# A change to a kernel

A Trainium2 kernel in raw Bass for eight cores. Each change is traced through the code before it is run; then its result is given, and at the end why.

## The inputs

From the reference program:

~~~python
D_MODEL = 2048
BATCH = 8
SEQ = 2048
DEPTH = 1
GRID_W = 64
Q_BLOCK = 128
A_HEADS = 8
A_HEAD_DIM = 64
A_V_DIM = 2 * A_HEAD_DIM
A_WIDTH = A_HEADS * A_V_DIM
B_HEADS = 8
B_KV_HEADS = 2
B_GROUP = B_HEADS // B_KV_HEADS
B_HEAD_DIM = 128
B_WIDTH = B_HEADS * B_HEAD_DIM
ROPE_SECTION = B_HEAD_DIM // 2
ROPE_THETA = 10000.0
N_BRANCHES = 2
IN_SIZES = (
    A_HEADS * 2 * A_HEAD_DIM,
    A_HEADS * 2 * A_HEAD_DIM,
    A_WIDTH,
    A_WIDTH,
    B_HEADS * B_HEAD_DIM,
    B_KV_HEADS * B_HEAD_DIM,
    B_KV_HEADS * B_HEAD_DIM,
    B_WIDTH,
    N_BRANCHES * D_MODEL,
)
IN_COLS = sum(IN_SIZES)
NORM_EPS = 1e-6
def setup_inputs(seed: int = 0) -> dict:
    key = jax.random.key(seed)
    ks = jax.random.split(key, 16)
    f32 = jnp.float32
    def gain(k, n):
        return (jnp.ones((DEPTH, n), f32) + 0.01 * jax.random.normal(k, (DEPTH, n), f32))
    return {
        "x": jax.random.normal(ks[0], (BATCH, SEQ, D_MODEL), f32),
        "norm_g": gain(ks[1], D_MODEL),
        "w_in": jax.random.normal(ks[2], (DEPTH, D_MODEL, IN_COLS), f32) * D_MODEL ** -0.5,
        "a_lambda_q1": 0.1 * jax.random.normal(ks[3], (DEPTH, A_HEAD_DIM), f32),
        "a_lambda_k1": 0.1 * jax.random.normal(ks[4], (DEPTH, A_HEAD_DIM), f32),
        "a_lambda_q2": 0.1 * jax.random.normal(ks[5], (DEPTH, A_HEAD_DIM), f32),
        "a_lambda_k2": 0.1 * jax.random.normal(ks[6], (DEPTH, A_HEAD_DIM), f32),
        "a_subln_g": gain(ks[7], A_V_DIM),
        "b_qnorm_g": gain(ks[8], B_HEAD_DIM),
        "b_knorm_g": gain(ks[9], B_HEAD_DIM),
        "w_proj_a": jax.random.normal(ks[10], (DEPTH, A_WIDTH, D_MODEL), f32) * A_WIDTH ** -0.5,
        "w_proj_b": jax.random.normal(ks[11], (DEPTH, B_WIDTH, D_MODEL), f32) * B_WIDTH ** -0.5,
        "w_out": jax.random.normal(ks[12], (DEPTH, D_MODEL, D_MODEL), f32) * D_MODEL ** -0.5,
        "final_g": jnp.ones((D_MODEL,), f32) + 0.01 * jax.random.normal(ks[13], (D_MODEL,), f32),
    }
~~~

## The kernel

This version passes the check below. Parts that the changes do not touch are left out, as marked.

~~~python
import math
from contextlib import ExitStack
import numpy as np
import concourse.bass as bass
import concourse.mybir as mybir
from concourse.bass_utils import run_bass_kernel_spmd
F32 = mybir.dt.float32
BF16 = mybir.dt.bfloat16
U8 = mybir.dt.uint8
AF = mybir.ActivationFunctionType
ALU = mybir.AluOpType
AX = mybir.AxisListType
S = 2048
D = 2048
KC = 16
NB = 16
BS = 512
# ... lines 18 to 20 left out
GRID_W = 64
NROW = BS // GRID_W
LAM_INIT = 0.8 - 0.6 * math.exp(0.0)
# ... lines 24 to 35 stand in the diff
    def __init__(self, sems, known):
        self.sems = sems
        self.total = {}
        self.value = {}
        self.known = known
    def up(self, name, key, by=1):
        self.total[name] = self.total.get(name, 0) + by
        self.value[(name, key)] = self.total[name]
        return self.sems[name], by
    def of(self, name, key):
        return self.sems[name], (self.known[(name, key)] if self.known else 1)
class Eng:
    def __init__(self, eng):
        self.eng = eng
        self.seen = {}
    def wait_ge(self, sem, value):
        if self.seen.get(id(sem), 0) < value:
            self.seen[id(sem)] = value
            self.eng.wait_ge(sem, value)
def fill_order():
    out = []
    for h in range(8):
        k, q = ("k", "q") if h < 7 else ("kB", "qB")
# ... lines 59 to 67 stand in the diff
        row = [("qB", h, 2), ("pv", J - 2), ("gB", h, 0), ("pv", J - 1), ("qB", h, 3), ("pv", J), ("gB", h, 1),
# ... lines 69 to 78 stand in the diff
T_ACT = {"g": 1.86, "gB": 1.86, "kB": 0.6, "qB": 0.6, "n": 0.8, "r": 1.25}
# ... lines 80 to 85 stand in the diff
    order = fill_order()
    for hh, head in enumerate(order):
        branch, h = ("A", hh) if hh < 8 else ("B", hh - 8)
        units = 64 if branch == "A" else 32
# ... lines 90 to 96 stand in the diff
        for u in range(units):
            i = len(rows)
# ... lines 99 to 105 stand in the diff
                                       hh < 7 and (u == units - 1 or pe + T_MM / 2 < total_pe * act / total_act)):
                x, k = steps[at]
                pe += width(x) * T_MM
# ... lines 109 to 111 left out
                else:
                    mine.append((x, k, k + 1))
# ... lines 114 to 119 left out
            assert at == len(steps) or u < units - 1
            parts.append(mine)
    return rows, parts, done, aux
ROWS, PARTS, DONE, AUX = rows_of_program()
NR = len(ROWS)
DONE_ROW = {x: i for i, names in enumerate(DONE) for x in names}
def tile_of(i):
    br, h, u = ROWS[i]
# ... lines 128 to 133 stand in the diff
    out = []
    for nb in range(NB):
        out += [("v0", nb), ("vb", nb)]
        if nb >= 4:
            out.append(("v1", nb - 4))
        if nb in (7, 9, 11, 15):
            out.append(("k", 0, (7, 9, 11, 15).index(nb)))
        if nb in (8, 10, 12):
            out.append(("q", 0, (8, 10, 12).index(nb)))
    return out + [("v1", nb) for nb in range(12, 16)]
def place_banks():
    bank, before = {}, {}
    last = {4: None, 5: None, 6: None}
    free = {4: 0.0, 5: 0.0, 6: 0.0}
# ... lines 148 to 166 stand in the diff
    kp, n = {0: None, 1: None}, 0
    for i in range(NR):
        for x in DONE[i]:
            if x[0] == "pv" and x[1] < 64:
# ... lines 171 to 177 stand in the diff
                E_BEFORE[x], e = e, x
        for a in AUX[i]:
            if a[0] == "n" or a[1][0] == "kB":
# ... lines 181 to 188 left out
    for half in range(2):
# ... lines 190 to 192 left out
WORDER = weight_order()
WSLOT = {k: i % NW for i, k in enumerate(WORDER)}
N_RING = len([k for k in WORDER if k[0] not in ("ga", "gb", "yz")])
def program(nc, known):
    def din(name, shape):
        return nc.dram_tensor(name, list(shape), F32, kind="ExternalInput").ap()
# ... lines 199 to 208 left out
    cid_d = din("cident", [128, 512])
# ... lines 210 to 216 left out
    up, of = C.up, C.of
    def sb(name, cols, dt=BF16):
        return nc.alloc_sbuf_tensor(name, [128, cols], dt).ap()
    U = [sb("u0", KC * 1024), sb("u1", KC * 1024)]
    U3 = [u.rearrange("p (k s) -> p k s", k=KC) for u in U]
    VR = sb("vr", 9 * 2048)
# ... lines 223 to 233 left out
    CID = sb("cid", 512)
    PCOL = sb("pcol_s", 3, F32)
    ROPE = sb("rope", 256, F32)
    SMALL = sb("small", 64, F32)
    SSQ = sb("ssq", 64, F32)
    ident, ones, swapm, dcorr = (CID[:, i * 128:(i + 1) * 128] for i in range(4))
# ... lines 240 to 244 left out
    SUMS, RCP = SMALL[:, 8:10], SMALL[:, 10:12]
    def asum(T, m, half):
        c = 16 + 4 * (T % 4) + 2 * m + half
        return SMALL[:, c:c + 1]
    def rq(h, t, n=1):
        c = 32 + 16 * (h % 2) + t
        return SMALL[:, c:c + n]
    KX = [[KXR[:, (2 * b + m) * 2048:(2 * b + m + 1) * 2048] for m in range(2)] for b in range(2)]
# ... lines 253 to 258 stand in the diff
    RA = TMP[:, 2048:4096].bitcast(F32)
    SQ = TMP[:, 4096:5120].bitcast(BF16)
    RS = TMP[:, 5120:7168].bitcast(F32)
# ... lines 262 to 264 left out
    kT = [KX[0][0], VR[:, 8 * 2048:9 * 2048]]
    WKB1 = P2[0].rearrange("p (k c) -> p k c", k=KC)
    oag = [VR[:, h * 2048:(h + 1) * 2048] for h in range(8)]
    obg = [KX[0][1], KX[1][0], KX[1][1], QX[1], KX[0][0], VB[:, 0:2048], P2[0], P2[1]]
# ... lines 269 to 274 stand in the diff
    WV = [[w.rearrange("p (k c) -> p k c", k=8) for w in ws] for ws in WV]
    WVB = TMP[:, 0:8192].bitcast(BF16).rearrange("p (k c) -> p k c", k=KC)
    mT0 = [WTR[:, c * 1024:(c + 1) * 1024] for c in range(12)] + [P1S[:, c * 1024:(c + 1) * 1024] for c in range(4)]
    sa = [TMP[:, i * 4096:i * 4096 + 2048].bitcast(F32) for i in range(2)]
    sbt = [TMP[:, i * 4096 + 2048:i * 4096 + 4096].bitcast(F32) for i in range(2)]
    WO = [[P1[2], P1S[:, 6144:8192], QX[0], VB[:, 2048:4096]],
          [VR[:, i * 2048:(i + 1) * 2048] for i in range(4)],
          [VR[:, i * 2048:(i + 1) * 2048] for i in range(4, 8)],
# ... lines 283 to 287 left out
    JK = VR[:, 8 * 2048:8 * 2048 + BS]
    PSA = nc.alloc_psum_tensor("psA", [128, 2048], F32).ap()
    PSB = nc.alloc_psum_tensor("psB", [128, 2048], F32).ap()
# ... lines 291 to 296 stand in the diff
        t0 = ts * 128 % 1024
        return (mT0[kc] if ts < 8 else U3[0][:, kc, :])[:, t0:t0 + 128]
    OUT = [(ts, ob) for ob in range(4) for ts in range(LEAD)] + [(ts, ob) for ts in range(LEAD, NB) for ob in range(4)]
    def tensor_program(eng):
        pe = Eng(eng)
        def wait_bank(x):
            b = BEFORE[x]
            if b is None:
                return
            if b[0] in ("v0", "vb"):
                pe.wait_ge(*of("ve", b))
            elif b[0] == "v1":
                pe.wait_ge(*of("vd", b))
            elif b[0] in ("k", "q"):
                pe.wait_ge(*of("kv", b))
            elif b[0] in ("g", "gB"):
                pe.wait_ge(*of("sg", b))
            elif b[0] in ("kB", "qB"):
# ... lines 315 to 320 stand in the diff
                pe.wait_ge(*of("sw", b[1]))
        def project(x, lo, hi):
            key = (x[0], x[1])
            if lo == 0:
                wait_bank(x)
                if key == ("kB", 1):
                    pe.wait_ge(*of("dwx", 0))
                else:
                    pe.wait_ge(*of("dw%d" % WSLOT[key], key))
            w = WKB1 if key == ("kB", 1) else W4[:, WSLOT[key]]
            for kc in range(lo, hi):
                r = eng.matmul(PS[BANK[x]][:, :], lhsT=w[:, kc, :], rhs=u_tokens(kc, x[2] * BS, BS),
# ... lines 333 to 350 stand in the diff
                v = VR4[:, J // 8 + 1, kb, :] if J < 64 else VB4[:, (J - 64) // 32, kb, :]
# ... lines 352 to 358 stand in the diff
            elif x[0] == "vb":
                pe.wait_ge(*of("dvb", 0))
                values(x, lambda kc: WVB[:, kc, :], 256)
            elif x[0] == "v1":
# ... lines 363 to 370 stand in the diff
        pe.wait_ge(*of("dcid", 0))
        def scores_a(i):
            T, m, half = tile_of(i)
            h, t = T // 16, T % 16
            if i >= 2:
                pe.wait_ge(*of("ex", i - 2))
            if h:
                pe.wait_ge(*of("dk1", (1, 32)))
            pe.wait_ge(*of("kv", ("k", h, 3)))
            pe.wait_ge(*of("kv", ("q", h, t // 4)))
# ... lines 381 to 396 left out
        def scores_b(i):
            T, m, half = tile_of(i)
            h, t = (T - 128) // 16, T % 16
            gk = h // 4
            pe.wait_ge(*of("ex", i - 2))
            pe.wait_ge(*of("ro", ("kB", gk, 3)))
            pe.wait_ge(*of("ro", ("qB", h, t // 4)))
# ... lines 404 to 407 left out
        def sums(kind, x):
            wait_bank((kind, x))
            if kind == "n":
                pe.wait_ge(*of("qd", x))
                eng.matmul(PS[BANK[("n", x)]][:, 0:256], lhsT=ones, rhs=SQ[:, 0:256], start=True, stop=True).then_inc(*up("nr", ("n", x)))
            else:
                pe.wait_ge(*of("sq", x))
                if x[0] == "qB":
                    for j in range(4):
                        eng.matmul(PS[BANK[("r", x)]][:, j:j + 1], lhsT=SQ[:, j * 128:(j + 1) * 128], rhs=ones[:, 0:1],
                                   start=True, stop=True)
                else:
                    eng.matmul(PS[BANK[("r", x)]][:, :], lhsT=ones, rhs=SQ, start=True, stop=True)
# ... lines 421 to 426 stand in the diff
            else:
                scores_b(i)
            for x, lo, hi in PARTS[i]:
                if x[0] == "pv":
                    weights_by_values(x[1], lo, hi)
                else:
# ... lines 433 to 438 stand in the diff
            key = (x, half, c)
            if n >= 2:
                pe.wait_ge(*of("gt", (n - 2, x)))
            pe.wait_ge(*of("dw%d" % WSLOT[key], key))
            for kc in range(KC):
                r = eng.matmul(PS[j][:, :], lhsT=W4[:, WSLOT[key], kc, :], rhs=u_tokens(kc, half * 1024 + tb * BS, BS),
                               start=(kc == 0), stop=(kc == KC - 1))
            r.then_inc(*up("pj", (x, n)))
        def branch(n, x):
            half, c, tb = n // 32, n // 2 % 16, n % 2
            j = (0 if n % 2 else 4) + (2 if x == "y" else 3)
            key = ("yz", half, c)
            src, k0 = (oag, 0) if x == "y" else (obg, 8)
            t0 = half * 1024 + tb * BS
            if n >= 2:
                pe.wait_ge(*of("mm", (n - 2, x)))
            if x == "y":
                pe.wait_ge(*of("ep", 63))
            else:
                pe.wait_ge(*of("oc", 127))
            pe.wait_ge(*of("dw%d" % WSLOT[key], key))
            for kc in range(8):
                r = eng.matmul(PS[j][:, :], lhsT=W4[:, WSLOT[key], k0 + kc, :], rhs=src[kc][:, t0:t0 + BS],
                               start=(kc == 0), stop=(kc == 7))
            r.then_inc(*up("pj", (x, n)))
        for j in (4, 5, 6):
            b = BANK_LAST[j]
            if b[0] in ("g", "gB"):
                pe.wait_ge(*of("sg", b))
            elif b[0] in ("n", "r"):
# ... lines 469 to 480 stand in the diff
        for n in range(64):
            if n >= 2:
# ... lines 483 to 486 left out
        for g, (ts, ob) in enumerate(OUT):
            if g < 8:
                pe.wait_ge(*of("mg", 62 + g // 4))
                pe.wait_ge(*of("gt", (62 + g // 4, "gb")))
            else:
                pe.wait_ge(*of("ad", g - 8))
            pe.wait_ge(*of("dwo%d" % ob, 3 if ob == 0 else 0))
            if ts >= 8:
                pe.wait_ge(*of("mg", 63))
# ... lines 496 to 499 left out
    def scalar_program(eng):
        act = Eng(eng)
        act.wait_ge(*of("sm", "prod"))
        eng.activation(out=ev, in_=prod, func=AF.Exp).then_inc(*up("nm", "ev"))
        def norm_x(nb):
            ss, ln, rr = (SSQ[:, k * NB + nb:k * NB + nb + 1] for k in range(3))
# ... lines 506 to 519 stand in the diff
            eng.activation(out=VR4[:, 1:5, nb, :], in_=PS[BANK[("v0", nb)]].rearrange("p (s d) -> p s d", s=4),
                           func=AF.Copy).then_inc(*up("ve", ("v0", nb)))
            act.wait_ge(*of("pj", ("vb", nb)))
            eng.activation(out=VB4[:, :, nb, :], in_=PS[BANK[("vb", nb)]][:, 0:256].rearrange("p (s d) -> p s d", s=2),
                           func=AF.Copy).then_inc(*up("ve", ("vb", nb)))
        def exp_row(i):
# ... lines 526 to 540 stand in the diff
                           accum_out=asum(T, m, half)).then_inc(*up("ex", i))
        def silu_exp(x):
            act.wait_ge(*of("pj", x))
            if E_BEFORE[x] is not None:
                act.wait_ge(*of("sg", E_BEFORE[x]))
            eng.activation(out=EM, in_=PS[BANK[x]][:, :], func=AF.Exp, scale=-1.0).then_inc(*up("em", (x, 0)))
# ... lines 547 to 549 left out
            eng.activation(out=EM, in_=EM, func=AF.Exp, scale=-1.0).then_inc(*up("em", x))
        def square(x):
            act.wait_ge(*of("pj", x))
            act.wait_ge(*of("kp", x))
            if SQ_BEFORE[("r", x)] is not None:
                act.wait_ge(*of("nr", SQ_BEFORE[("r", x)]))
            eng.activation(out=SQ, in_=PS[BANK[x]][:, :], func=AF.Square).then_inc(*up("sq", x))
        def rsqrt_queries(x):
            r4 = rq(x[1], 4 * x[2], 4)
            act.wait_ge(*of("nr", ("r", x)))
            eng.activation(out=r4, in_=PS[BANK[("r", x)]][:, 0:4], func=AF.Ln, bias=128 * EPS).then_inc(*up("ln", ("r", x)))
            act.wait_ge(*of("ln", ("r", x)))
            eng.activation(out=r4, in_=r4, func=AF.Exp, scale=-0.5).then_inc(*up("rs", ("r", x)))
# ... lines 563 to 599 left out
        for g, (ts, ob) in enumerate(OUT):
# ... lines 601 to 607 left out
            eng.activation(out=JK, in_=t[:, ob * BS:(ob + 1) * BS], func=AF.Square, accum_out=ss4[:, ob:ob + 1]).then_inc(*up("fn", g))
            if ob == 3:
                ss, ln, rr = (SSQ[:, 32 + 3 * (ts % 8) + k:33 + 3 * (ts % 8) + k] for k in range(3))
                if ts >= 8:
                    act.wait_ge(*of("rd", ts - 8))
                act.wait_ge(*of("fn", g))
                eng.activation(out=JK[:, 0:4], in_=ss4, func=AF.Copy, accum_out=ss).then_inc(*up("fn", ("ss", ts)))
                act.wait_ge(*of("fn", ("ss", ts)))
                eng.activation(out=ln, in_=ss, func=AF.Ln, scale=1.0 / D, bias=EPS).then_inc(*up("fn", ("ln", ts)))
                act.wait_ge(*of("fn", ("ln", ts)))
                eng.activation(out=rr, in_=ln, func=AF.Exp, scale=-0.5).then_inc(*up("fn", ("rr", ts)))
    def vector_program(eng):
# ... lines 620 to 622 left out
        eng.tensor_tensor(out=LPROD, in0=LAMV[:, 0:128], in1=LAMV[:, 128:256], op=ALU.mult).then_inc(*up("sm", "lprod"))
        dve.wait_ge(*of("sm", "lprod"))
        eng.reduce_sum(out=prod, in_=LPROD.rearrange("p (a b) -> p a b", a=2), axis=AX.X).then_inc(*up("sm", "prod"))
        dve.wait_ge(*of("nm", "ev"))
        eng.tensor_tensor(out=lam, in0=SMALL[:, 2:3], in1=SMALL[:, 3:4], op=ALU.subtract).then_inc(*up("sm", "lam"))
        dve.wait_ge(*of("sm", "lam"))
        eng.tensor_scalar(out=neglam, in0=lam, scalar1=LAM_INIT, scalar2=-1.0, op0=ALU.add, op1=ALU.mult).then_inc(*up("sm", "neglam"))
        eng.tensor_scalar(out=sub08, in0=sub_col, scalar1=1.0 - LAM_INIT, scalar2=None, op0=ALU.mult).then_inc(*up("sm", "sub08"))
        def scale_x(nb):
            dve.wait_ge(*of("dng", 0))
# ... lines 633 to 639 stand in the diff
            dve.wait_ge(*of("pj", ("v1", nb)))
            eng.tensor_copy(out=VR4[:, 5:9, nb, :],
                            in_=PS[BANK[("v1", nb)]].rearrange("p (s d) -> p s d", s=4)).then_inc(*up("vd", ("v1", nb)))
        def keys_out(x):
            _, h, tb = x
# ... lines 645 to 649 left out
            r.then_inc(*up("kv", x))
        def queries_out(x):
            _, h, tb = x
            dve.wait_ge(*of("pj", x))
            if h:
                dve.wait_ge(*of("sc", last_row((h - 1) * 16 + 4 * tb + 3)))
            for m in range(2):
# ... lines 657 to 665 stand in the diff
                values_out(nb - 4)
            if nb in (7, 9, 11, 15):
                keys_out(("k", 0, (7, 9, 11, 15).index(nb)))
            if nb in (8, 10, 12):
                queries_out(("q", 0, (8, 10, 12).index(nb)))
        for nb in range(12, 16):
            values_out(nb)
        dve.wait_ge(*of("sm", "sub08"))
        def normalise_a(T):
# ... lines 675 to 677 left out
            dve.wait_ge(*of("ex", i))
            eng.tensor_tensor(out=SUMS, in0=s4[:, :, 0], in1=s4[:, :, 1], op=ALU.add).then_inc(*up("ns", (T, 0)))
            dve.wait_ge(*of("ns", (T, 0)))
            eng.reciprocal(out=RCP, in_=SUMS).then_inc(*up("ns", (T, 1)))
            dve.wait_ge(*of("ns", (T, 1)))
            eng.tensor_scalar(out=P2[T % 2], in0=P2[T % 2], scalar1=RCP[:, 1:2], scalar2=neglam, op0=ALU.mult,
                              op1=ALU.mult).then_inc(*up("ns", (T, 2)))
            eng.tensor_scalar(out=P1[T % 3], in0=P1[T % 3], scalar1=RCP[:, 0:1], scalar2=None, op0=ALU.mult).then_inc(*up("ns", (T, 3)))
            dve.wait_ge(*of("ns", (T, 3)))
            eng.tensor_tensor(out=P1[T % 3], in0=P1[T % 3], in1=P2[T % 2], op=ALU.add).then_inc(*up("wn", T))
        def normalise_b(T):
            i = last_row(T)
            a0 = 16 + 4 * (T % 4)
            dve.wait_ge(*of("ex", i))
            eng.tensor_tensor(out=SUMS[:, 0:1], in0=SMALL[:, a0:a0 + 1], in1=SMALL[:, a0 + 1:a0 + 2], op=ALU.add).then_inc(*up("ns", (T, 0)))
# ... lines 693 to 699 stand in the diff
            if J:
                dve.wait_ge(*of("ep", J - 1))
            eng.tensor_copy(out=OT, in_=PS[7][:, 0:256]).then_inc(*up("oc", J))
            dve.wait_ge(*of("oc", J))
            if b is not None:
                dve.wait_ge(*of("nr", b))
            eng.tensor_tensor(out=SQ[:, 0:256], in0=OT, in1=OT, op=ALU.mult).then_inc(*up("qd", J))
        def output_a2(J):
            h, j = J // 8, J % 8
            dve.wait_ge(*of("rs", ("n", J)))
            dve.wait_ge(*of("sg", ("g", h, j // 2)))
            dve.wait_ge(*of("oc", J))
            eng.tensor_tensor(out=OT, in0=OT, in1=RS[:, 0:256], op=ALU.mult).then_inc(*up("rp", ("A", J)))
            dve.wait_ge(*of("rp", ("A", J)))
            eng.scalar_tensor_tensor(out=oag[h][:, j * 256:(j + 1) * 256], in0=OT, scalar=sub08,
                                     in1=SG[j // 2][:, j % 2 * 256:j % 2 * 256 + 256], op0=ALU.mult,
                                     op1=ALU.mult).then_inc(*up("ep", J))
        def output_b(J):
            h, j = (J - 64) // 8, J % 8
            dve.wait_ge(*of("pv", J))
# ... lines 720 to 725 stand in the diff
        def gain_times(x):
            dve.wait_ge(*of("pj", x))
            if KP_BEFORE[x] is not None:
                dve.wait_ge(*of("nr", ("r", KP_BEFORE[x])))
            eng.tensor_scalar(out=KP[KP_SLOT[x]], in0=PS[BANK[x]][:, :], scalar1=gains[x[0]], scalar2=None, op0=ALU.mult).then_inc(*up("kp", x))
        def rope(x):
            kind, h, tb = x
            dst = kT[h] if kind == "kB" else qT
# ... lines 734 to 737 left out
            dve.wait_ge(*of("kp", x))
            for half in range(2):
# ... lines 740 to 746 left out
                eng.tensor_tensor(out=ps[p_, :].rearrange("p (a b) -> p a b", b=64),
                                  in0=ps[p_, :].rearrange("p (a b) -> p a b", b=64), in1=st,
                                  op=ALU.mult).then_inc(*up("rp", (x, 1 + 2 * half)))
                eng.tensor_tensor(out=RA[p_, :].rearrange("p (a b) -> p a b", b=64),
                                  in0=KP[KP_SLOT[x]][p_, :].rearrange("p (a b) -> p a b", b=64), in1=ct,
                                  op=ALU.mult).then_inc(*up("rp", (x, 2 + 2 * half)))
            dve.wait_ge(*of("rp", (x, 4)))
            if kind == "qB":
                dve.wait_ge(*of("sc", last_row((112 if h == 0 else 128 + (h - 1) * 16) + 4 * tb + 3)))
                eng.tensor_tensor(out=dst[:, tb * BS:(tb + 1) * BS], in0=RA, in1=ps, op=ALU.add).then_inc(*up("ro", x))
                return
            eng.tensor_tensor(out=RA, in0=RA, in1=ps, op=ALU.add).then_inc(*up("sw", x))
            dve.wait_ge(*of("sw", x))
# ... lines 760 to 762 left out
            eng.tensor_tensor(out=dst[:, tb * BS:(tb + 1) * BS], in0=RA, in1=RS, op=ALU.mult).then_inc(*up("ro", x))
        def first_after(i):
            for x in DONE[i]:
                if x[0] == "k":
                    keys_out(x)
                elif x[0] == "q":
                    queries_out(x)
                elif x[0] in ("kB", "qB"):
# ... lines 771 to 777 stand in the diff
                if x[0] in ("g", "gB"):
                    silu_end(x)
            for kind, x in AUX[i]:
                if kind == "n":
                    output_a2(x)
# ... lines 783 to 788 stand in the diff
                first_after(i - 1)
            T = tile_of(i)[0]
            if i == last_row(T):
                if T < 128:
# ... lines 793 to 802 stand in the diff
            j = 0 if n % 2 else 4
            dve.wait_ge(*of("gt", (n, "ga")))
            dve.wait_ge(*of("pj", ("y", n)))
            eng.tensor_tensor(out=sa[n % 2], in0=PS[j + 2][:, :], in1=sa[n % 2], op=ALU.mult).then_inc(*up("mm", (n, "y")))
            dve.wait_ge(*of("gt", (n, "gb")))
            dve.wait_ge(*of("pj", ("z", n)))
            eng.tensor_tensor(out=sbt[n % 2], in0=PS[j + 3][:, :], in1=sbt[n % 2], op=ALU.mult).then_inc(*up("mm", (n, "z")))
            dve.wait_ge(*of("mm", (n, "z")))
            dst = (mT0[c] if half == 0 else U3[0][:, c, :])[:, tb * BS:(tb + 1) * BS]
            eng.tensor_tensor(out=dst, in0=sa[n % 2], in1=sbt[n % 2], op=ALU.add).then_inc(*up("mg", n))
        def finish_tile(ts):
# ... lines 814 to 817 left out
            for half in range(2):
                c_ = slice(half * 1024, half * 1024 + 1024)
                r = eng.scalar_tensor_tensor(out=t[:, c_], in0=t[:, c_], scalar=rr, in1=FG[:, c_], op0=ALU.mult, op1=ALU.mult)
                r.then_inc(*up("rd", (ts, 0) if half == 0 else ts))
        for g, (ts, ob) in enumerate(OUT):
# ... lines 823 to 825 left out
            eng.tensor_tensor(out=t[:, ob * BS:(ob + 1) * BS], in0=PS[(g + 4) % 8][:, :], in1=t[:, ob * BS:(ob + 1) * BS],
                              op=ALU.add).then_inc(*up("ad", g))
# ... lines 828 to 830 left out
    def gpsimd_program(eng):
        pool = Eng(eng)
        def ring(i):
            key = WORDER[i]
            slot = i % NW
            if i in (2, 3):
                pool.wait_ge(*of("pj", ("v0", NB - 1)))
# ... lines 838 to 845 left out
            elif key[0] in ("ga", "gb"):
                src = win_d[CHUNK[key[0]] + key[2]]
            else:
                src = win_d[CHUNK[key[0]] + key[1]]
            eng.dma_start(out=WR[:, slot * 2048:(slot + 1) * 2048], in_=src).then_inc(*up("dw%d" % slot, key, 16))
        def values_weights(hf, q):
            src = wv_d[hf][:, q * 2048:(q + 1) * 2048].rearrange("p (k c) -> p k c", k=4)
            eng.dma_start(out=WV[hf][q // 2][:, q % 2 * 4:q % 2 * 4 + 4, :], in_=src).then_inc(*up("dv%d" % hf, q, 16))
# ... lines 854 to 859 stand in the diff
        for q in range(4):
            pool.wait_ge(*of("xb", q))
            values_weights(1, q)
        pool.wait_ge(*of("xb", 4))
# ... lines 864 to 870 stand in the diff
        pool.wait_ge(*of("mz", ("k", 1)))
        for m in range(2):
            positions(QX[m], qaug_d, "daug", ("q", m))
# ... lines 874 to 876 left out
        pool.wait_ge(*of("pj", ("v1", NB - 1)))
        for m in range(2):
            eng.memset(KX[1][m][64:128, :], 0.0).then_inc(*up("mz", ("k1", m)))
        pool.wait_ge(*of("mz", ("k1", 1)))
        for m in range(2):
            positions(KX[1][m], kaug_d, "dk1", m)
        for i in range(4, len(WORDER)):
            ring(i)
            if WORDER[i] == ("gB", 0):
                pool.wait_ge(*of("wn", 127))
                eng.dma_start(out=P2[0], in_=win_d[CHUNK["kB"] + 1]).then_inc(*up("dwx", 0, 16))
# ... lines 888 to 892 left out
        eng.dma_start(out=VR[:, 0:8192], in_=wout_d[1]).then_inc(*up("dwo1", 0, 16))
        eng.dma_start(out=VR[:, 8192:16384], in_=wout_d[2]).then_inc(*up("dwo2", 0, 16))
        eng.dma_start(out=KXR, in_=wout_d[3]).then_inc(*up("dwo3", 0, 16))
    def sync_program(eng):
        sp = Eng(eng)
        eng.dma_start(out=PCOL[:, :], in_=pcol_d[:, :]).then_inc(*up("dc0", 0, 16))
        eng.dma_start(out=LAMV, in_=lamv_d[:, :]).then_inc(*up("dc1", 0, 16))
        eng.dma_start(out=xs[0], in_=x_d[0:128, :]).then_inc(*up("dx0", 0, 16))
        eng.dma_start(out=NG, in_=ng_d[:, :]).then_inc(*up("dng", 0, 16))
# ... lines 902 to 920 stand in the diff
        for ts in range(4):
            x_tile(ts)
        sp.wait_ge(*of("pj", ("z", 63)))
        for ts in range(4, NX):
            x_tile(ts)
        sp.wait_ge(*of("mg", 63))
        eng.dma_start(out=FG, in_=fg_d[:, :]).then_inc(*up("dfg", 0, 16))
        for ts in range(NB):
            rows_ = slice(ts * 128, (ts + 1) * 128)
            if ts == NB - 1:
                sp.wait_ge(*of("rd", (ts, 0)))
                eng.dma_start(out=out_d[rows_, 0:1024], in_=xh[ts % NX][:, 0:1024]).then_inc(*up("do%d" % (ts % NX), (ts, 0), 16))
                sp.wait_ge(*of("rd", ts))
                eng.dma_start(out=out_d[rows_, 1024:2048], in_=xh[ts % NX][:, 1024:2048]).then_inc(*up("dlast", 0, 16))
                continue
            sp.wait_ge(*of("rd", ts))
            eng.dma_start(out=out_d[rows_, :], in_=xh[ts % NX]).then_inc(*up("do%d" % (ts % NX), ts, 16))
            if ts + NX < NB:
                sp.wait_ge(*of("do%d" % (ts % NX), ts))
                x_tile(ts + NX)
        for ts in range(NB - NX, NB - 1):
            sp.wait_ge(*of("do%d" % (ts % NX), ts))
        sp.wait_ge(*of("do%d" % ((NB - 1) % NX), (NB - 1, 0)))
        sp.wait_ge(*of("dlast", 0))
# ... lines 945 to 958 left out
def make_consts(S):
    ident = np.eye(128, dtype=np.float32)
# ... lines 961 to 973 left out
    rows = np.arange(32, dtype=np.float32)
# ... lines 975 to 1024 left out
def kernel(x, norm_g, w_in, a_lambda_q1, a_lambda_k1, a_lambda_q2, a_lambda_k2, a_subln_g, b_qnorm_g,
           b_knorm_g, w_proj_a, w_proj_b, w_out, final_g):
    x = np.asarray(x)
    B, S, _ = x.shape
# ... lines 1029 to 1036 left out
~~~

## The check

Each version is built for the chip and then run in the instruction-level simulator with its race detector on. The run must end, and the outputs must be finite and agree with the reference within bounds. A version can fail by a data race, a semaphore race, a deadlock, NaN or inf, wrong values, a read of memory that it has not written, or a refusal by the build. The simulator fills memory that was never written with NaN and refuses most reads of bytes that still belong to an earlier tile.

## Change 1, to the kernel above

~~~diff
--- before.py
+++ after.py
@@ -24,12 +24,13 @@
 NW = 4
 NX = 7
 LEAD = 7
+T_TR = 0.63
 CHUNK = {"q": 0, "k": 8, "g": 16, "qB": 24, "kB": 32, "gB": 34, "ga": 42, "gb": 58}
 SEMS = ("pj", "sc", "pv", "nr", "ot",
         "nm", "ve", "ex", "em", "sq", "ln", "rs", "gt", "fn",
-        "sm", "xb", "vd", "kv", "ns", "wn", "sg", "oc", "qd", "ep", "kp", "rp", "sw", "ro", "mm", "mg", "ad", "rd", "mz",
+        "sm", "xb", "vd", "kv", "ns", "wn", "sg", "oc", "qd", "ep", "kp", "rp", "sw", "ro", "mm", "mg", "ad", "rd", "mz", "xt", "ud", "ua",
         "dc0", "dc1", "dng", "drope", "dcid", "dv0", "dv1", "dvb", "daug", "dk1", "dwx", "dfg", "dlast",
-        "dt0", "dt1", "dt2") \
+        "tr", "tv") \
     + tuple(f"dw{i}" for i in range(NW)) + tuple(f"dx{i}" for i in range(NX)) + tuple(f"do{i}" for i in range(NX)) \
     + tuple(f"dwo{i}" for i in range(4))
 class Counts:
@@ -59,9 +60,11 @@
         n = h + 1 if h < 7 else 0
         prev = [("pv", 8 * (h - 1) + j) if h else None for j in (6, 7)]
         pv = [("pv", 8 * h + j) for j in range(6)]
-        row = [("q", h, 3), prev[0], (k, n, 0), prev[1], ("g", h, 0), (k, n, 1), pv[0], (k, n, 2), pv[1],
-                    ("g", h, 1), pv[2], (k, n, 3), pv[3], (q, n, 0), ("g", h, 2), pv[4], (q, n, 1), pv[5],
-                    (q, n, 2), ("g", h, 3)]
+        late = [(q, n, 0), pv[3]] if h < 7 else [pv[3], (q, n, 0)]
+        last = [(q, n, 2), pv[5]] if h < 7 else [pv[5], (q, n, 2)]
+        row = [("q", h, 3), prev[0], (k, n, 0), ("g", h, 0), prev[1], (k, n, 1), pv[0], (k, n, 2), pv[1],
+                    ("g", h, 1), pv[2], (k, n, 3), *late, ("g", h, 2), pv[4], (q, n, 1),
+                    *last, ("g", h, 3)]
         out.append([x for x in row if x != ("qB", 0, 2)])
     for h in range(8):
         J = 64 + 8 * h
@@ -69,10 +72,12 @@
                ("pv", J + 1), ("qB", h + 1, 0), ("pv", J + 2), ("gB", h, 2), ("pv", J + 3), ("qB", h + 1, 1),
                ("pv", J + 4), ("gB", h, 3), ("pv", J + 5)]
         if h == 0:
-            row[3], row[4] = row[4], row[3]
-        if h in (1, 2):
-            row.insert(3, ("kB", 1, 2 * h - 2))
-            row.insert(8, ("kB", 1, 2 * h - 1))
+            row = [("pv", 62), ("qB", 0, 2), ("gB", 0, 0), ("pv", 63), ("qB", 0, 3), ("pv", 64), ("gB", 0, 1),
+                   ("qB", 1, 0), ("pv", 65), ("gB", 0, 2), ("pv", 66), ("kB", 1, 0), ("pv", 67), ("qB", 1, 1), ("pv", 68),
+                   ("gB", 0, 3), ("pv", 69)]
+        elif h < 4:
+            row = [x for k in range(0, 16, 2) for x in ((row[k], row[k - 1]) if k else (row[0],))] + [row[15]]
+            row.insert(8, ("kB", 1, h))
         out.append([x for x in row if x[0] != "qB" or x[1] < 8])
     return [[x for x in row if x] for row in out]
 T_EXP, T_MM = 1.22, 0.2157
@@ -80,6 +85,12 @@
 AUX_LAG = 3
 def width(x):
     return 0.5 if x[0] == "pv" else 1.0
+def turn_row(T, c):
+    return 4 * T + (7 if T < 127 else 5) + c if T < 128 else 512 + 2 * (T - 128) + 3 + c
+TURN = [[] for _ in range(768 + 12)]
+for T_ in range(254):
+    for c_ in range(2):
+        TURN[turn_row(T_, c_)].append((T_, c_))
 def rows_of_program():
     rows, parts = [], []
     done, aux = [[] for _ in range(768 + 12)], [[] for _ in range(768 + 12)]
@@ -90,7 +101,7 @@
         steps = [(x, k) for x in head for k in range(16)]
         total_act = units * T_EXP + sum(T_ACT.get(x[0], T_ACT["n"] if x[0] == "pv" and x[1] < 64 else 0.0)
                                         + (T_ACT["r"] if x[0] in ("kB", "qB") else 0.0) for x in head)
-        total_pe = units * 2 * T_MM + sum(width(x) * T_MM for x, k in steps)
+        total_pe = units * 2 * T_MM + T_TR * sum(len(TURN[len(rows) + u]) for u in range(units)) + sum(width(x) * T_MM for x, k in steps)
         quarters = [(n, k) for n, x in enumerate(head) for k in ((8, 16) if x[0] == "pv" else (4, 8, 12, 16))]
         act = pe = 0.0
         at = 0
@@ -99,7 +110,7 @@
             rows.append((branch, h, u))
             act += T_EXP + sum(T_ACT.get(x[0], 0.0) for x in (done[i - 1] if i else []))
             act += sum(T_ACT[a[0]] for a in (aux[i - 1] if i else []))
-            pe += 2 * T_MM
+            pe += 2 * T_MM + T_TR * len(TURN[i])
             mine = []
             goal = (u + 1) * len(quarters) // units
             while at < len(steps) and (at < 16 * quarters[goal - 1][0] + quarters[goal - 1][1] if goal and hh >= 7 else
@@ -128,6 +139,9 @@
     if br == "A":
         return h * 16 + u // 4, u // 2 % 2, u % 2
     return 128 + h * 16 + u // 2, 0, u % 2
+def slot_of(T):
+    return T % 4 if 128 <= T < 240 else T % 3
+P_BEFORE = {T: max([t for t in range(T) if slot_of(t) == slot_of(T)], default=None) for T in range(256)}
 def last_row(T):
     return T * 4 + 3 if T < 128 else 512 + (T - 128) * 2 + 1
 def stage0_order():
@@ -148,19 +162,33 @@
     for n, x in enumerate(stage0_order()):
         b = 4 + n % 3
         bank[x], before[x], last[b] = b, last[b], x
-    def take(x, until):
-        b = min(free, key=lambda j: (free[j], j))
+    def take(x, until, row):
+        closed = [j for j in free if not (last[j] in DONE_ROW and DONE_ROW[last[j]] > row)]
+        b = min(closed, key=lambda j: (free[j], j))
         bank[x], before[x], last[b], free[b] = b, last[b], x, until
+    waiting = []
     for i in range(NR):
         for x, lo, hi in PARTS[i]:
             if x[0] != "pv" and lo == 0:
-                take(x, DONE_ROW[x] + (3.0 if x[0][0] == "g" else 2.0))
+                take(x, DONE_ROW[x] + (3.0 if x[0][0] == "g" else 2.0), i)
         for kind, x in AUX[i]:
-            take((kind, x), i + (1.3 if kind == "r" and x[0] == "qB" else 1.7))
+            take((kind, x), i + (1.3 if kind == "r" and x[0] == "qB" else 1.7), i)
             if kind == "r":
-                take(("w", x), i + 3.2)
+                take(("w", x), i + 3.2, i)
+        waiting += TURN[i]
+        TURN[i] = []
+        while waiting and min([free[j] for j in free if not (last[j] in DONE_ROW and DONE_ROW[last[j]] > i)] + [9e9]) <= i + 0.3:
+            T, c = waiting.pop(0)
+            TURN[i].append((T, c))
+            take(("t", T, c), i + 1.0, i)
+    assert not waiting
     return bank, before, last
 BANK, BEFORE, BANK_LAST = place_banks()
+TURN_AT = {t: i for i, ts in enumerate(TURN) for t in ts}
+for i_ in range(NR):
+    for x_, lo_, hi_ in PARTS[i_]:
+        if x_[0] == "pv" and lo_ == 0:
+            assert TURN_AT[2 * x_[1] + 1, 1] < i_
 SQ_BEFORE, RS_BEFORE, E_BEFORE, KP_BEFORE, KP_SLOT = {}, {}, {}, {}, {}
 def chain_uses():
     sq = rs = e = None
@@ -171,7 +199,7 @@
                 SQ_BEFORE[("n", x[1])], sq = sq, ("n", x[1])
             elif x[0] in ("kB", "qB"):
                 SQ_BEFORE[("r", x)], sq = sq, ("r", x)
-                s, n = (n % 2, n + 1) if i >= 544 else (0, 0)
+                s, n = (n % 2, n + 1) if i >= 532 else (0, 0)
                 KP_SLOT[x], KP_BEFORE[x], kp[s] = s, kp[s], x
                 assert KP_BEFORE[x] is None or i - DONE_ROW[KP_BEFORE[x]] >= AUX_LAG + 2
             elif x[0] in ("g", "gB"):
@@ -253,6 +281,7 @@
     QX = [QXR[:, m * 2048:(m + 1) * 2048] for m in range(2)]
     P1 = [P1S[:, i * 2048:(i + 1) * 2048] for i in range(3)]
     P2 = [P2R[:, i * 2048:(i + 1) * 2048] for i in range(2)]
+    PW = P1 + [P2[1]]
     SG = [P1S[:, 6144 + i * BS:6144 + (i + 1) * BS] for i in range(4)]
     WT = [WTR[:, i * 4096:(i + 1) * 4096].rearrange("p (k q) -> p k q", k=NB) for i in range(3)]
     EM = TMP[:, 0:2048].bitcast(F32)
@@ -269,6 +298,7 @@
     xs = [WTR[:, i * 4096:(i + 1) * 4096].bitcast(F32) for i in range(2)]
     xb = P1[0:2]
     NG = P2R.bitcast(F32)
+    JX = VR[:, 0:2048]
     LAMV = ROPE
     LPROD = TMP[:, 8192:8704].bitcast(F32)
     WV = [[WR[:, 4096:8192], P1S[:, 4096:8192]], [KXR[:, 4096:8192], WTR[:, 8192:12288]]]
@@ -291,6 +321,8 @@
     PS = [(PSA if j < 4 else PSB)[:, (j % 4) * 512:(j % 4 + 1) * 512] for j in range(8)]
     def pair(i):
         return PSA[:, (i % 2) * 1024:(i % 2 + 1) * 1024]
+    def turn_bank(T, c):
+        return PS[2 * (T - 254) + c if T >= 254 else BANK[("t", T, c)]][:, :].bitcast(BF16)
     def u_tokens(kc, t0, n):
         return U3[t0 // 1024][:, kc, t0 % 1024:t0 % 1024 + n]
     def m_of(ts, kc):
@@ -315,6 +347,8 @@
                 pe.wait_ge(*of("sq", b))
             elif b[0] in ("n", "r"):
                 pe.wait_ge(*of("ln", b))
+            elif b[0] == "t":
+                pe.wait_ge(*of("tv", b))
             elif b[1][0] == "qB":
                 pe.wait_ge(*of("ro", b[1]))
             else:
@@ -333,18 +367,32 @@
                                start=(kc == 0), stop=(kc == KC - 1))
             if hi == KC:
                 r.then_inc(*up("pj", x))
+        def wait_tile(nb):
+            pe.wait_ge(*of("ud", nb))
+            pe.wait_ge(*of("ua", nb))
+        def transposes(nb):
+            pe.wait_ge(*of("dcid", 0))
+            pe.wait_ge(*of("xb", nb))
+            if nb >= 2:
+                pe.wait_ge(*of("ud", nb - 2))
+                pe.wait_ge(*of("ua", nb - 2))
+            for kc in range(KC):
+                bank = PS[2 * (nb % 2) + kc // 8][:, :].bitcast(BF16)
+                r = eng.transpose(bank[:, kc % 8 * 128:(kc % 8 + 1) * 128], xb[nb % 2][:, kc * 128:(kc + 1) * 128], ident)
+                if kc % 8 == 7:
+                    r.then_inc(*up("xt", (nb, kc // 8)))
         def values(x, w, n):
             wait_bank(x)
             nb = x[1]
-            pe.wait_ge(*of("dt%d" % (nb % 2), ("x", nb)))
+            wait_tile(nb)
             for kc in range(KC):
                 r = eng.matmul(PS[BANK[x]][:, 0:n], lhsT=u_tokens(kc, nb * 128, 128), rhs=w(kc),
                                start=(kc == 0), stop=(kc == KC - 1))
             r.then_inc(*up("pj", x))
         def weights_by_values(J, lo, hi):
             if lo == 0:
-                pe.wait_ge(*of("dt%d" % (2 * J % 3), 2 * J))
-                pe.wait_ge(*of("dt%d" % ((2 * J + 1) % 3), 2 * J + 1))
+                pe.wait_ge(*of("tv", ("t", 2 * J, 1)))
+                pe.wait_ge(*of("tv", ("t", 2 * J + 1, 1)))
                 if J:
                     pe.wait_ge(*of("oc", J - 1))
             for kb in range(lo, hi):
@@ -352,7 +400,10 @@
                 r = eng.matmul(PS[7][:, 0:256], lhsT=v, rhs=WT[J % 3][:, kb, :], start=(kb == 0), stop=(kb == NB - 1))
             if hi == NB:
                 r.then_inc(*up("pv", J))
+        transposes(0)
         for x in stage0_order():
+            if x[0] == "v0" and x[1] + 1 < NB:
+                transposes(x[1] + 1)
             if x[0] == "v0":
                 pe.wait_ge(*of("dv0", 3))
                 values(x, lambda kc: WV[0][kc // 8][:, kc % 8, :], 512)
@@ -363,8 +414,8 @@
                 pe.wait_ge(*of("dv1", 3))
                 values(x, lambda kc: WV[1][kc // 8][:, kc % 8, :], 512)
             else:
-                pe.wait_ge(*of("dt0", ("x", 4 * x[2] + 2)))
-                pe.wait_ge(*of("dt1", ("x", 4 * x[2] + 3)))
+                wait_tile(4 * x[2] + 2)
+                wait_tile(4 * x[2] + 3)
                 project(x, 0, KC)
         pe.wait_ge(*of("nm", (NB - 1, 0)))
         pe.wait_ge(*of("daug", (("k", 1), 32)))
@@ -421,6 +472,15 @@
                 wait_bank(("w", x))
                 pe.wait_ge(*of("kp", x))
                 eng.matmul(PS[BANK[("w", x)]][:, :], lhsT=swapm, rhs=KP[KP_SLOT[x]], start=True, stop=True).then_inc(*up("nr", ("r", x)))
+        def turn(T, c):
+            x = ("t", T, c)
+            if T < 254:
+                wait_bank(x)
+            pe.wait_ge(*of("wn", T))
+            for k in range(8):
+                kb = 8 * c + k
+                r = eng.transpose(turn_bank(T, c)[:, k * 128:(k + 1) * 128], PW[slot_of(T)][:, kb * 128:(kb + 1) * 128], ident)
+            r.then_inc(*up("tr", x))
         for i in range(NR):
             if i < 512:
                 scores_a(i)
@@ -433,6 +493,8 @@
                     project(x, lo, hi)
             for kind, x in AUX[i]:
                 sums(kind, x)
+            for T, c in TURN[i]:
+                turn(T, c)
         def gate(n, x):
             half, c, tb = n // 32, n // 2 % 16, n % 2
             j = (0 if n % 2 else 4) + (x == "gb")
@@ -469,12 +531,20 @@
                 pe.wait_ge(*of("ln", b))
             elif b[0] == "w":
                 pe.wait_ge(*of("ro", b[1]))
+            elif b[0] == "t":
+                pe.wait_ge(*of("tv", b))
             else:
                 pe.wait_ge(*of("sq", b))
         gate(0, "ga")
         weights_by_values(126, 0, NB)
+        pe.wait_ge(*of("ex", NR - 2))
+        turn(254, 0)
+        turn(254, 1)
         gate(0, "gb")
         pe.wait_ge(*of("ex", NR - 1))
+        turn(255, 0)
+        turn(255, 1)
+        pe.wait_ge(*of("tv", ("t", 254, 1)))
         gate(1, "ga")
         weights_by_values(127, 0, NB)
         gate(1, "gb")
@@ -506,14 +576,21 @@
             act.wait_ge(*of("dx%d" % (nb % 2), nb))
             if nb:
                 act.wait_ge(*of("nm", (nb - 1, 0)))
-            eng.activation(out=PSA, in_=xs[nb % 2], func=AF.Square, accum_out=ss).then_inc(*up("nm", (nb, 0)))
+            eng.activation(out=JX, in_=xs[nb % 2], func=AF.Square, accum_out=ss).then_inc(*up("nm", (nb, 0)))
             act.wait_ge(*of("nm", (nb, 0)))
             eng.activation(out=ln, in_=ss, func=AF.Ln, scale=1.0 / D, bias=EPS).then_inc(*up("nm", (nb, 1)))
             act.wait_ge(*of("nm", (nb, 1)))
             eng.activation(out=rr, in_=ln, func=AF.Exp, scale=-0.5).then_inc(*up("nm", (nb, 2)))
+        def half_out(nb):
+            act.wait_ge(*of("xt", (nb, 1)))
+            eng.activation(out=U3[nb // 8][:, 8:16, nb % 8 * 128:(nb % 8 + 1) * 128], in_=PS[2 * (nb % 2) + 1][:, :].bitcast(BF16).rearrange(
+                "p (k s) -> p k s", k=8), func=AF.Copy).then_inc(*up("ua", nb))
         norm_x(0)
+        half_out(0)
         norm_x(1)
         for nb in range(NB):
+            if nb + 1 < NB:
+                half_out(nb + 1)
             if nb + 2 < NB:
                 norm_x(nb + 2)
             act.wait_ge(*of("pj", ("v0", nb)))
@@ -526,15 +603,16 @@
             T, m, half = tile_of(i)
             act.wait_ge(*of("sc", i))
             if T >= 128:
-                dst, scale = P1[T % 3], rq((T - 128) // 16, T % 16)
+                dst, scale = PW[slot_of(T)], rq((T - 128) // 16, T % 16)
                 act.wait_ge(*of("rs", ("r", ("qB", (T - 128) // 16, T % 16 // 4))))
             else:
                 dst, scale = (P2[T % 2] if m else P1[T % 3]), float(2.0 ** (-(T // 16 + 1)))
-            if m == 0 and half == 0 and T >= 3:
-                act.wait_ge(*of("dt%d" % (T % 3), T - 3))
+            if m == 0 and half == 0 and P_BEFORE[T] is not None:
+                act.wait_ge(*of("tr", ("t", P_BEFORE[T], 1)))
+            if T == 131:
+                act.wait_ge(*of("wn", 127))
             if m == 0 and half == 0 and T < 3:
-                act.wait_ge(*of("dt0", ("x", 14)))
-                act.wait_ge(*of("dt1", ("x", 15)))
+                act.wait_ge(*of("xt", (NB - 1, 1)))
             if m == 1 and half == 0 and T >= 2:
                 act.wait_ge(*of("wn", T - 2))
             eng.activation(out=dst[:, half * 1024:(half + 1) * 1024], in_=pair(i), func=AF.Exp, scale=scale,
@@ -633,7 +711,7 @@
             dve.wait_ge(*of("dx%d" % (nb % 2), nb))
             dve.wait_ge(*of("nm", (nb, 2)))
             if nb >= 2:
-                dve.wait_ge(*of("dt%d" % (nb % 2), ("x", nb - 2)))
+                dve.wait_ge(*of("xt", (nb - 2, 1)))
             eng.scalar_tensor_tensor(out=xb[nb % 2], in0=xs[nb % 2], scalar=SSQ[:, 2 * NB + nb:2 * NB + nb + 1], in1=NG,
                                      op0=ALU.mult, op1=ALU.mult).then_inc(*up("xb", nb))
         def values_out(nb):
@@ -657,9 +735,16 @@
                 r = eng.tensor_scalar(out=QX[m][0:64, tb * BS:(tb + 1) * BS], in0=PS[BANK[x]][64 * m:64 * m + 64, :],
                                       scalar1=float(2.0 ** (h - 2)), scalar2=None, op0=ALU.mult)
             r.then_inc(*up("kv", x))
+        def half_out(nb):
+            dve.wait_ge(*of("xt", (nb, 0)))
+            eng.tensor_copy(out=U3[nb // 8][:, 0:8, nb % 8 * 128:(nb % 8 + 1) * 128], in_=PS[2 * (nb % 2)][:, :].bitcast(BF16).rearrange(
+                "p (k s) -> p k s", k=8)).then_inc(*up("ud", nb))
         scale_x(0)
+        half_out(0)
         scale_x(1)
         for nb in range(NB):
+            if nb + 1 < NB:
+                half_out(nb + 1)
             if nb + 2 < NB:
                 scale_x(nb + 2)
             if nb >= 4:
@@ -693,7 +778,7 @@
             dve.wait_ge(*of("ns", (T, 0)))
             eng.reciprocal(out=RCP[:, 0:1], in_=SUMS[:, 0:1]).then_inc(*up("ns", (T, 1)))
             dve.wait_ge(*of("ns", (T, 1)))
-            eng.tensor_scalar(out=P1[T % 3], in0=P1[T % 3], scalar1=RCP[:, 0:1], scalar2=None, op0=ALU.mult).then_inc(*up("wn", T))
+            eng.tensor_scalar(out=PW[slot_of(T)], in0=PW[slot_of(T)], scalar1=RCP[:, 0:1], scalar2=None, op0=ALU.mult).then_inc(*up("wn", T))
         def output_a(J):
             b = SQ_BEFORE[("n", J)]
             dve.wait_ge(*of("pv", J))
@@ -720,6 +805,13 @@
             dve.wait_ge(*of("sg", ("gB", h, j // 2)))
             eng.tensor_tensor(out=obg[h][:, j * 256:(j + 1) * 256], in0=PS[7][:, 0:256],
                               in1=SG[j // 2][:, j % 2 * 256:j % 2 * 256 + 256], op=ALU.mult).then_inc(*up("oc", J))
+        def turn_out(T, c):
+            J = T // 2
+            if J >= 3:
+                dve.wait_ge(*of("pv", J - 3))
+            dve.wait_ge(*of("tr", ("t", T, c)))
+            eng.tensor_copy(out=WT[J % 3][:, 8 * c:8 * c + 8, T % 2 * 128:T % 2 * 128 + 128],
+                            in_=turn_bank(T, c).rearrange("p (k q) -> p k q", k=8)).then_inc(*up("tv", ("t", T, c)))
         def silu_end(x):
             dve.wait_ge(*of("em", x))
             eng.tensor_tensor(out=SG[x[2]], in0=PS[BANK[x]][:, :], in1=EM, op=ALU.mult).then_inc(*up("sg", x))
@@ -771,7 +863,9 @@
                     gain_times(x)
                 elif x[0] == "pv" and x[1] < 64:
                     output_a(x[1])
-                elif x[0] == "pv":
+        def products_out(i):
+            for x in DONE[i]:
+                if x[0] == "pv" and x[1] >= 64:
                     output_b(x[1])
         def then_after(i):
             for x in DONE[i]:
@@ -783,6 +877,10 @@
                 else:
                     rope(x)
         for i in range(NR):
+            if i >= 1:
+                products_out(i - 1)
+                for T, c in TURN[i - 1]:
+                    turn_out(T, c)
             if i >= 2:
                 then_after(i - 2)
             if i >= 1:
@@ -793,10 +891,16 @@
                     normalise_a(T)
                 else:
                     normalise_b(T)
+        products_out(NR - 1)
+        for T, c in TURN[NR - 1]:
+            turn_out(T, c)
         then_after(NR - 2)
         first_after(NR - 1)
         then_after(NR - 1)
         output_b(126)
+        for T in (254, 255):
+            turn_out(T, 0)
+            turn_out(T, 1)
         output_b(127)
         for n in range(64):
             half, c, tb = n // 32, n // 2 % 16, n % 2
@@ -854,6 +958,7 @@
         def positions(dst, src, sem, key):
             for r0 in (0, 32):
                 eng.dma_start(out=dst[64 + r0:68 + r0, :], in_=src[r0:r0 + 4, :]).then_inc(*up(sem, (key, r0), 16))
+        eng.dma_start(out=CID, in_=cid_d[:, :]).then_inc(*up("dcid", 0, 16))
         for q in range(4):
             values_weights(0, q)
         eng.dma_start(out=TMP[:, 0:8192].bitcast(BF16), in_=wvb_d[:, :]).then_inc(*up("dvb", 0, 16))
@@ -864,7 +969,6 @@
         ring(0)
         pool.wait_ge(*of("xb", 5))
         ring(1)
-        eng.dma_start(out=CID, in_=cid_d[:, :]).then_inc(*up("dcid", 0, 16))
         for m in range(2):
             eng.memset(QX[m][64:128, :], 0.0).then_inc(*up("mz", ("q", m)))
             eng.memset(KX[0][m][64:128, :], 0.0).then_inc(*up("mz", ("k", m)))
@@ -902,19 +1006,10 @@
         eng.dma_start(out=xs[1], in_=x_d[128:256, :]).then_inc(*up("dx1", 1, 16))
         for nb in range(NB):
             sp.wait_ge(*of("xb", nb))
-            eng.dma_start_transpose(out=U3[nb // 8][:, :, nb % 8 * 128:(nb % 8 + 1) * 128],
-                                    in_=xb[nb % 2]).then_inc(*up("dt%d" % (nb % 2), ("x", nb), 16))
             if nb + 2 < NB:
                 eng.dma_start(out=xs[nb % 2], in_=x_d[(nb + 2) * 128:(nb + 3) * 128, :]).then_inc(*up("dx%d" % (nb % 2), nb + 2, 16))
         sp.wait_ge(*of("sm", "prod"))
         eng.dma_start(out=ROPE, in_=crope_d[:, :]).then_inc(*up("drope", 0, 16))
-        for T in range(256):
-            J = T // 2
-            if J >= 3:
-                sp.wait_ge(*of("pv", J - 3))
-            sp.wait_ge(*of("wn", T))
-            eng.dma_start_transpose(out=WT[J % 3][:, :, T % 2 * 128:T % 2 * 128 + 128],
-                                    in_=P1[T % 3]).then_inc(*up("dt%d" % (T % 3), T, 16))
         def x_tile(ts):
             eng.dma_start(out=xh[ts % NX], in_=x_d[ts * 128:(ts + 1) * 128, :]).then_inc(*up("dx%d" % (ts % NX), ("E", ts), 16))
         sp.wait_ge(*of("pj", ("gb", 63)))
~~~

### Trace

1. The hunks, in order.
- Constants and semaphores: `T_TR`; adds `xt`, `ud`, `ua`, `tr`, `tv`; drops `dt0..dt2`.
- `fill_order`: reorders the A heads and B heads 0 to 3. `("kB", 1, *)` now falls in B heads 0, 1, 2, 3.
- `TURN`: rows for PE transposes of tiles 0 to 253, two halves each.
- `slot_of`, `P_BEFORE`, `PW`: a fourth weight slot, `P2[1]`, for T in 128..239.
- `place_banks`: banks 4, 5, 6 also hold `("t", T, c)`; open banks are excluded.
- KP threshold moves from 544 to 532.
- `JX = VR[:, 0:2048]` replaces PSA as the square's discard output.
- PE: `transposes` (banks 0..3) and `turn` (banks 4..6, tail 0..3).
- ACT: `half_out`, new exp waits. DVE: `half_out`, `turn_out`, `products_out`.
- Pool: CID loads first. SP: both DMA transpose blocks go.

2. Layout and legality. `PS[...].bitcast(BF16)` gives 1024 columns in a 2 KiB bank, so eight 128-column transposes fill it. The Trainium skill says a 2-byte transpose writes aligned pairs correctly at unit step and even runs, and overwrites. Both hold here. bf16 PSUM reads by ACT and DVE are allowed. For kc=9, bank column 128+s holds `xb[s, 9*128+p]`, and ACT copies it to `U3[..., 9, s]`. `turn_out` writes blocks `8*c..8*c+8` at `T%2*128`, the layout that `weights_by_values` reads. Legal and correctly indexed.

3. Stage 0, nb=0,1. PE waits `dcid`, `xb 0`, writes banks 0 and 1, and increments `xt` to 1 and 2. DVE reads bank 0 after 1; ACT reads bank 1 after 2. `transposes(1)` uses banks 2 and 3; `transposes(2)` waits `ud 0` and `ua 0`. Does a cycle arise? ACT runs norm 0, half 0, norm 1, half 1, norm 2, then waits `pj v0 0`. DVE runs scale 0, half 0, scale 1, half 1, scale 2. PE runs `transposes(1)` before `v0 0`. Each wait points to something earlier. At nb=8, `transposes(9)` needs `xb 9`, issued in DVE's iteration 7 before `values_out(3)`, and `ud 7`, `ua 7`, older still. At nb=15 there is no further tile. No cycle.

4. Stage 0 overwrites. `scale_x(nb)` waits `xt (nb-2,1)`, after every read of that xb buffer, because matmuls complete in program order. Scores first use banks 0 to 3 after PE has passed `wait_tile(14)` and `wait_tile(15)`. For T<3, ACT waits `xt (15,1)`, which follows `xb 15`, hence the last NG and xb reads.

5. Is JX free? Value copies write `VR4[:, 1:5]` and `[:, 5:9]`; section 0 is later `oag[0]`, first written after `pv 0`. ACT waits for its previous `nm` before rewriting JX. The VR4 definition is left out, but `VR4[..., J // 8 + 1, ...]` starts at section 1. Clear.

6. CID is requested on Pool before the value weights; transposes and scores wait `dcid`. Every `dt` reader in the printed diff becomes `xt`, `ud/ua`, `tr` or `tv`.

7. Weight slots. T=128 reuses slot 0 after 126, T=129 slot 1 after 127, T=130 slot 2 after 125. T=131 takes `P2[1]` with no predecessor, but waits `wn 127`, after the last A read of that buffer. T=135 waits `tr (131,1)`. T=240, 241, 242 follow 236, 237, 238, and 243 follows 240. Could `obg[7] = P2[1]` be written while 239 is unread? `output_b(120)` waits `pv 120`, which follows turn 241 and therefore turn 239 on PE. Clear.

8. Can a turn come too late for its successor? Turn 0 is wanted in rows 7 and 8; T=3 starts at row 12, and PE only needs `ex 12` at row 14. Turn 126 is wanted at 511 and 512; `ex 512` needs it, and PE waits that at row 514. Turn 127 at 513 and 514 must be in by row 515, for T=129. In B, T=140 has rows 539 and 540; T=144 starts at 544, needed at 546. Slack exists, but at the boundary only one row; the generated placement cannot be fully replayed because parts are left out.

9. Bank waits. A turn takes a bank only if `free <= i + 0.3` and its last projection is not still open. A g bank is free at DONE+3, `silu_end` runs in iteration DONE+2; a `w` at a+3.2, and rope runs at a+2; an `n` at a+1.7 waits only ACT's `ln`. A turn itself is free at i+1.0, and its copy starts iteration i+1, reachable since iteration i needs only `ex i` and older work. PE order PARTS, AUX, TURN equals the placement order.

10. Does `products_out` wait on DVE itself? `output_b` in iteration p+1 needs `sg`, produced in iteration g+2; since `products_out` now precedes `then_after(p-1)`, g must be at most p-2. For h=0, gB 1 is followed by qB, pv65, gB 2, then pv66, its first reader. For h=1, gB 1, pv72, qB, kB, pv73, gB 2, pv74. For h=7, gB 1, pv121, then pv122. In the last case nothing but pv121 separates them, since `("qB", 8, *)` is removed. There pv121 and pv122 are each half a unit. Head 7 has 8 pv, 4 gB and 2 qB, ten units in 32 rows, about 3.2 rows per unit, so pv122 finishes about 3.2 rows after gB 1. The condition g ≤ p-2 holds, narrowly. The same spacing holds for gB 2 with pv124, and gB 0, pv119, qB, pv120 is wider.

11. Adjacent pv in B, such as J+4 and J+5 for h=1: PE may wait `oc J+4` inside row p. DVE reaches `products_out(p)` first in iteration p+1, before `turn_out` of row p, so that closes. A-phase pvs have a whole projection between them, about six rows per step, beyond the lag of `output_a2`.

12. `turn_out` waits `pv J-3`. In A, a head has 16 units over 64 rows: pv0 ends near row 22, the turn of J+3 at 31; pv4 near 50, turn 63. pv2 starts near 32, its turns end at 28. The build asserts `TURN_AT` before each pv in `PARTS`.

13. kB 1. `kT[1]` is VR section 8, the values of A head 7. pv63 ends near row 520; kB 1,0 near 535, rope later. `P2[0]` holds its weights until B head 3; `obg[6]` comes in head 6. KP's second buffer is left out; by these rows its first use is qB 1,1 near row 539.

14. Tail. `turn(254)` writes banks 0 and 1 after `ex 766`; `turn(255)` banks 2 and 3 after `ex 767`. `gate(1)` waits `tv (254,1)`; branch 1 follows pv127, which waits `tv (255,1)`. DVE issues `output_b(126)`, then the four copies. SP still waits `pj ("gb", 63)` before its x tiles.

15. Weighing. No fault was found in the printed lines. The riskiest new access is T=131's write into `P2[1]`, closed by `act.wait_ge(*of("wn", 127))`, and its later reuse by `obg[7]`, closed by `slot_of` ending at 240. The remaining risk is a hang from a turn delayed at rows 512 to 515 or the narrow spacing in head 7. The forecast is a pass.

Verdict before the run: it passes the check (chance of passing: 77 in 100).

### Result

The version passed the check.

## Why change 1 passed

A near version deadlocked:

~~~text
DeadlockException: Deadlock detected!
simulate(): machine quiescent with 5 timeline(s) still parked — deadlock:
  Core 0: PE waits for DVE, DVE waits for PE.
  Core 0: PE is stuck at I-7997 (EventSemaphore, just before kernel.py:461): s_tv (Sem150) is 232 and must be >= 233. DVE I-25179 (TensorCopy, kernel.py:798) would add 1, but comes 3 instructions after I-25176, where DVE is stuck; 279 more instructions would add to it.
  Core 0: DVE is stuck at I-25176 (EventSemaphore, just before kernel.py:776): s_nr (Sem103) is 57 and must be >= 58. PE I-7999 (Matmult, kernel.py:461) would add 1, but comes 2 instructions after I-7997, where PE is stuck; 46 more instructions would add to it.
[cut]
~~~

From that version to this one (the hunks that bear on the fault; 11 others are left out):

~~~diff
--- before.py
+++ after.py
@@ -849,8 +864,8 @@
                 elif x[0] == "pv" and x[1] < 64:
                     output_a(x[1])
-                elif x[0] == "pv":
+        def products_out(i):
+            for x in DONE[i]:
+                if x[0] == "pv" and x[1] >= 64:
                     output_b(x[1])
-            for T, c in TURN[i]:
-                turn_out(T, c)
         def then_after(i):
             for x in DONE[i]:
@@ -863,4 +878,8 @@
                     rope(x)
         for i in range(NR):
+            if i >= 1:
+                products_out(i - 1)
+                for T, c in TURN[i - 1]:
+                    turn_out(T, c)
             if i >= 2:
                 then_after(i - 2)
~~~

The riskiest point is DVE order within one iteration, where `output_a` meets a turn's copy.

In the near version `first_after` ran `output_a`, then `turn_out`. The message puts DVE waiting for `s_nr` 58. PE stands two instructions before a Matmult that adds it, waiting for `s_tv` 233, which DVE's later TensorCopy would give. The 233rd copy is (116, 0), since 2·116+1 = 233; its `turn_row` is 4·116+7 = 471.

Head 7 spreads 60 quarters over 64 rows: `("kB", 0, 1)`, the list's `(k, n, 1)`, ends at quarter 20, row 469, and `("pv", 56)` at quarter 22, row 471. With `AUX_LAG = 3`, the kB sums fall likely in row 472. So `output_a(56)` waits for `nr` of that sum, whose `("w", x)` product waits, through `wait_bank`, for the copy queued behind `output_a`. The message's count agrees with this pair: the `n` sums of J = 0 to 55 and the sum of `("kB", 0, 0)` make 57, so the 58th `nr` is that of `("kB", 0, 1)`, provided the near version, whose schedule is not printed, orders head 7 alike.

Now `for T, c in TURN[i - 1]: turn_out(T, c)` stands before `first_after(i - 1)`, so the copy is issued first; it needs only its transposes and an older `pv`. One quarter at most per row keeps pv at least two rows behind the kB, and a row's turns follow its `sums` on PE. The deciding rule, in-order engine streams, is seen in the message.

On a chip. No chip run of this version is shown, and a pass in the simulator leaves that open.

The trace in hindsight. The forecast was right, but the trace never tested the wait that hung the near version. Step 9 came closest by putting the copy first in iteration i+1. Its "iteration i needs only `ex i` and older work" is false: iteration 472 also runs `output_a(56)`, which waits for `nr` from row 472's sums, issued on PE after that row's scores (row likely, from `AUX_LAG`). Step 11 checked `oc`, not this `nr` wait. Step 15 named `P2[1]` as the riskiest access; the copy order was. Steps 5, 8 and 13 leaned on left-out lines. The pass settles, for the simulator, the doubts about rows 512 to 515 and head 7's spacing.

To carry over. When a PSUM bank is shared between PE transposes and other products, check that the DVE copy freeing it is not queued behind a DVE wait that a later product in that bank must satisfy.
